# A change to a kernel

A Trainium2 kernel in raw Bass. Each change is traced through the code before it is run; then its result is given, and at the end why.

## The inputs

From the reference program:

~~~python
D_MODEL = 1024
BATCH = 1
SEQ = 256
DEPTH = 2
GRID_W = 64
CTX_LEN = 256
HEAD_DIM = 64
N_HEADS_TOTAL = D_MODEL // HEAD_DIM
A_HEADS = N_HEADS_TOTAL // 2
A_KV_HEADS = A_HEADS // 4
A_REP = A_HEADS // A_KV_HEADS
B_HEADS = N_HEADS_TOTAL // 4
C_HEADS = N_HEADS_TOTAL // 4
DIFF_DIM = HEAD_DIM // 2
WIN_H_MAX = 8
WIN_W = 16
Q_BLOCK = 128
FFN_DIM = ((8 * D_MODEL // 3 + 127) // 128) * 128
ROPE_THETA = 10000.0
EPS = 1e-6
IN_SIZES = (A_HEADS * HEAD_DIM, A_KV_HEADS * HEAD_DIM, A_KV_HEADS * HEAD_DIM,
            B_HEADS * HEAD_DIM, B_HEADS * HEAD_DIM, B_HEADS * HEAD_DIM,
            C_HEADS * HEAD_DIM, C_HEADS * HEAD_DIM, C_HEADS * HEAD_DIM)
IN_COLS = A_HEADS * HEAD_DIM + 2 * A_KV_HEADS * HEAD_DIM + 3 * B_HEADS * HEAD_DIM + 3 * C_HEADS * HEAD_DIM
N_META = 16
BLOCK = 128
N_PAD = BLOCK - N_META
FOX_HEADS = 8
FOX_HEAD_DIM = D_MODEL // 16
FOX_WIDTH = FOX_HEADS * FOX_HEAD_DIM
GLA_HEADS = 4
GLA_WIDTH = D_MODEL // 2
GLA_DK = GLA_DV // 2
def setup_inputs(seed=0):
    out = dict(first_inputs(seed))
    for name, value in second_inputs(seed + 1).items():
        if name != "x":
            out[name + "_2"] = value
    return out
def setup_inputs(seed=0):
    import zlib
    import numpy as np
    out = dict(_drawn_inputs(seed))
    spreads = {}
    factors = {'g_norm1': 8.0,
     'gq_a': 8.0,
     'gk_a': 8.0,
     'gq_b': 8.0,
     'gk_b': 8.0,
     'rpb_b': 8.0,
     'gq_c': 8.0,
     'gk_c': 8.0,
     'lambda_q1': 6.446,
     'lambda_k1': 5.477,
     'lambda_q2': 5.983,
     'lambda_k2': 3.208,
     'g_subln': 22.815,
     'g_norm2': 5.505,
     'conv_b': 5.971,
     'g_gla_out_2': 95.966,
     'g_post_ffn1_2': 24.032,
     'g_pre_ffn2_2': 22.549,
     'g_post_ffn2_2': 45.577,
     'w_alpha_up_2': 4.149,
     'b_alpha_2': 8.0,
     'b_f_2': 64.0,
     'g_pre_ffn1_2': 8.0,
     'g_pre_mix_2': 8.0,
     'g_post_mix_2': 26.657}
    for name, (base, spread) in spreads.items():
        noise = np.random.default_rng([zlib.crc32(name.encode()), seed]).standard_normal(out[name].shape)
        drawn = base * np.exp(spread * noise) if base else spread * noise
        out[name] = __import__('jax').numpy.asarray(drawn.astype(out[name].dtype))
    for name, factor in factors.items():
        out[name] = (out[name] * factor).astype(out[name].dtype)
    return out
~~~

## The kernel

This version passes the check below. Parts that the changes do not touch are left out, as marked.

~~~python
import math
from contextlib import ExitStack
import numpy as np
import concourse.bass as bass
from concourse import mybir
F32 = mybir.dt.float32
F32R = mybir.dt.float32r
I32 = mybir.dt.int32
ALU = mybir.AluOpType
ACT = mybir.ActivationFunctionType
AX = mybir.AxisListType
P = 128
D = 1024
KT = D // P
FT = 22
TX = 256
TC = 256
T1 = TX + TC
NMETA = 16
T2 = NMETA + TX
EPS = 1e-6
NEG = -1e30
RING = 4
CH = KT * P
ADA_RING = 4
AHEAD = 3
GROUP = 3
# ... lines 28 to 35 left out
FIRST_GV, FIRST_FV, FIRST_FQK, FIRST_GR, FIRST_GATE = 5, 9, 13, 21, 25
# ... lines 37 to 71 left out
        self.name, self.source, self.n, self.tiles, self.n0, self.g0 = name, source, n, tiles, n0, g0
# ... lines 73 to 84 left out
    for name, source, n, tiles in spec:
# ... lines 86 to 96 left out
def build_program(nc, io):
# ... lines 98 to 100 left out
    with ctx:
        top = [0]
        def sb(name, shape, dtype=F32, at=None):
            size = 4 * int(np.prod(shape[1:]))
            size = -(-size // 32) * 32
            if at is None:
                at = top[0]
                top[0] += size
            return nc.alloc_sbuf_tensor_at(name, [P] + list(shape[1:]), dtype, offset=base + at)
        slab_bytes = 212832
        slab = ctx.enter_context(nc.sbuf_tensor("slab", [P, slab_bytes // 4], F32))
        base = nc.sbuf_base - slab_bytes if nc.sbuf_base >= slab_bytes else 0
        xT = sb("xT", [P, KT, T1])
        hH = sb("hH", [P, KT, T1], F32R)
        hL = sb("hL", [P, KT, T1], F32R)
# ... lines 116 to 118 left out
        ident = sb("ident", [P, P])
        ones = sb("ones", [P, P])
        cols = sb("cols", [P, n_rows])
        eps_col = sb("eps_col", [P, 1])
        mod = sb("mod", [P, NADA, 2])
        amod = sb("amod", [P, 2, KT, 2])
# ... lines 125 to 130 stand in the diff
        arena = top[0]
        actH = sb("actH", [P, FT, T1], F32R)
        actL = sb("actL", [P, FT, T1], F32R)
        ffn_top = top[0]
        conv = sb("conv", [P, 2, 2, T1])
        act32 = sb("act32", [P, 2, T1])
        first_top = top[0]
        top[0] = ffn_top
        nsq0 = sb("nsq0", [P, KT, T2])
        nrstd0 = sb("nrstd0", [P, 3, T2])
        assert top[0] <= first_top
        top[0] = arena
        nsq = sb("nsq", [P, KT, T1])
        nh32 = sb("nh32", [P, KT, T1])
        nrstd = sb("nrstd", [P, 2, T1])
        ada_raw = sb("ada_raw", [P, ADA_RING, CH])
        ada_rows = sb("ada_rows", [P, 2, 4 * P])
# ... lines 148 to 171 stand in the diff
        silu_pad = sb("silu_pad", [P, KT, 32])
        assert top[0] <= slab_bytes, top[0]
        top[0] = arena
        actH2 = sb("actH2", [P, FT, T2], F32R)
# ... lines 176 to 180 left out
        keep = top[0]
# ... lines 182 to 184 left out
        norm2_top = top[0]
        top[0] = keep
        foxHL = nc.alloc_sbuf_tensor_at("foxHL", [P, 8, T2], F32R, offset=base + keep)
        qk2 = sb("qk2", [P, 12, T2])
        glaH = nc.alloc_sbuf_tensor_at("glaH", [P, 4, T2], F32R, offset=base + top[0])
        glaL = nc.alloc_sbuf_tensor_at("glaL", [P, 4, T2], F32R, offset=base + top[0] + 16 * T2)
# ... lines 191 to 196 left out
        top[0] = arena
# ... lines 198 to 217 left out
        top[0] = fox_at
# ... lines 219 to 224 left out
        top[0] = max(mix_top, norm2_top, shared_top)
        assert top[0] <= slab_bytes, top[0]
        ps = ctx.enter_context(nc.psum_tensor("ps", [P, 8, BANK], F32))
        def sem(name):
            return ctx.enter_context(nc.semaphore(name))
# ... lines 230 to 247 left out
        act_chain = sem("act_chain")
        dve_chain = sem("dve_chain")
        consts_set = sem("consts_set")
# ... lines 251 to 256 stand in the diff
        mod_ready = sem("mod_ready")
        sq_ready = sem("sq_ready")
        ss_ready = sem("ss_ready")
# ... lines 260 to 267 left out
        head_ss = sem("head_ss")
        head_ln = sem("head_ln")
        head_rs = sem("head_rs")
        head_n = sem("head_n")
# ... lines 272 to 277 stand in the diff
        pair_exp = sem("pair_exp")
        pair_inv = sem("pair_inv")
        pair_scaled = sem("pair_scaled")
        pair_pt = sem("pair_pt")
# ... lines 282 to 358 left out
        before = None
# ... lines 360 to 377 left out
        def segments(n):
            if n.T == T1:
                return ((0, TX, 0, X0, X0), (TX, TC, 1, 0, 0))
            return ((0, TX, 0, X0, 0),)
        def xs(k):
            return xT[:, k, X2:T1]
        class PairStep:
            def __init__(self, l, n, idx, qt, m, ends):
# ... lines 386 to 388 left out
                self.nk, self.k0 = (T1, 0) if qt < 2 else (TC, TX)
                self.opens, self.closes = m == 0, p < 6 or m == 1
                self.first, self.last = qt == 0 and m == 0, ends
                q0 = qt * P
                self.q, self.k, self.bias, self.v = [], [], [], []
# ... lines 394 to 412 stand in the diff
            out, tiles = [], 4 if l == 0 else 2
            for idx, p in enumerate(PAIRS):
                maps = 2 if p >= 6 else 1
                for qt in range(tiles):
                    for m in range(maps):
                        out.append(PairStep(l, len(out), idx, qt, m, qt == tiles - 1 and m == maps - 1))
            assert len(out) == PAIR_STEPS[l]
            return out
        class FoxStep:
            def __init__(self, l, i):
                self.i, self.g, self.p, self.qt = i, FOX_STEPS * l + i, i // 3, i % 3
                self.q0, self.m = TILES2[self.qt]
                self.nk = self.q0 + self.m
        def fox_step(l, i):
            return FoxStep(l, i) if 0 <= i < FOX_STEPS else None
        def head_tiles(l):
            tq = T1 if l == 0 else TX
            return ([(8, 1, 0, 0, T1), (9, 3, 0, None, T1), (10, 3, 0, None, T1), (11, 5, 1, 1, T1), (12, 5, 1, 1, T1)]
                    + [(t, 0, 0, 0, tq) for t in range(4)] + [(4, 2, 0, None, tq), (5, 2, 0, None, tq)]
                    + [(6, 4, 1, 1, tq), (7, 4, 1, 1, tq)])
        N_HEADT = 13
# ... lines 434 to 436 left out
        N_ROPE = ropes_before[-1]
# ... lines 438 to 440 left out
        def roped_by(l, i):
            return N_ROPE * l + ropes_before[i] + 1
# ... lines 443 to 454 left out
        def _(sp):
# ... lines 456 to 461 left out
            for st in stages.values():
# ... lines 463 to 465 left out
                for s in steps(sp, st.n, 12 if down else RING):
                    slot = (st.n0 + s.k) % RING
                    sp.wait_ge(l_split, st.n0 + s.j + 1)
                    if down:
                        part = s.k % 3
                        size = DOWN_PARTS[part] * P
                        src = w[bass.ds(s.over(0, 3), 1), :, part * CH:part * CH + size].rearrange("o p c -> (o p) c")
                    else:
                        size = CH
                        src = w[bass.ds(s.j + first, 1)].rearrange("o p c -> (o p) c")
                    sp.dma_start(raw[:, slot, 0:size], src).then_inc(raw_loaded[slot], 16)
            sp.wait_ge(x_ready, 4 * 8 + 6)
            sp.dma_start(io["out"].rearrange("(k p) t -> p k t", p=P), xT[:, :, X0:T1]).then_inc(out_done, 16)
            sp.wait_ge(out_done, 16)
        @block.gpsimd
        def _(pool):
            pool.dma_start(ident[:], io["ident"]).then_inc(tables_loaded, 16)
            pool.dma_start(xT[:, :, X0:T1], io["xT"].rearrange("(k p) t -> p k t", p=P)).then_inc(x_loaded, 16)
            pool.dma_start(xT[:, :, 0:TC], io["ctxT"].rearrange("(k p) t -> p k t", p=P)).then_inc(x_loaded, 16)
            for l in range(2):
# ... lines 486 to 488 left out
                pool.dma_start(band[:], io["band"]).then_inc(attn_tables, 16)
# ... lines 490 to 507 left out
            for l in range(2):
                pool.wait_ge(y_ready, y_tiles[f"down1_{l}"] + 8)
                for dst, name in ((mask[:, T2 - P:T2], "causal"), (lmask[:], "lmask"), (wal[32:48], "wal%d" % l)):
                    src = io["w_alpha"][l].rearrange("r (t c) -> r t c", c=P) if name.startswith("wal") else io[name]
                    pool.dma_start(dst, src).then_inc(mix_tables, 16)
        @block.tensor
        def _(pe):
# ... lines 515 to 520 left out
            def first_group(st, high, low, base, src=(hH, hL)):
                tiles = [((st.n0 + c) % RING, (st.g0 + c) % 4) for c in range(GROUP)]
# ... lines 523 to 525 left out
                for k in range(KT):
                    pe.wait_ge(high, base + k + 1)
# ... lines 528 to 531 left out
                    pe.wait_ge(low, base + k + 1)
# ... lines 533 to 613 left out
            def norm(n):
                pe.wait_ge(sum_ready, n.idx + 1)
                pe.matmul(ps[:, 5, 0:n.T], ones[:], n.nrstd[:, 0, 0:n.T], start=True, stop=True).then_inc(ss_ready, 1)
# ... lines 617 to 619 left out
                pe.wait_ge(sq_ready, 8 * n.idx + 8)
                pe.matmul(ps[:, 5, 0:T2], ones[:], n.nsq[:, KT - 1, :], start=False, stop=True).then_inc(ss_ready, 1)
            def pair_attention(l):
                def scores(st):
# ... lines 624 to 637 stand in the diff
                    if st.g >= 1:
                        pe.wait_ge(even_copied, st.g)
                        pe.wait_ge(odd_copied, st.g)
                    for c in range(2):
                        for k0 in range(0, st.nk, P):
                            last = pe.transpose(ps[:, 4 + c, k0:k0 + P], probs[:, st.g % 4, c, k0:k0 + P], ident[:])
                    last.then_inc(pair_pt, 1)
                def values(st):
# ... lines 646 to 651 left out
                    for kt in range(st.nk // P):
                        for c in range(2):
                            last = pe.matmul(ps[64 * c:64 * c + 64, st.bank, st.qt * P:(st.qt + 1) * P],
                                             v_tok[:, st.k0 // P + kt, st.v[c]:st.v[c] + 64],
                                             probsT[:, st.g % 2, c, kt * P:(kt + 1) * P],
                                             start=st.opens and kt == 0, stop=st.closes and kt == st.nk // P - 1)
# ... lines 658 to 679 left out
            for l in range(2):
# ... lines 681 to 686 left out
                else:
                    pe.wait_ge(silu_c_ready, 1)
# ... lines 689 to 702 left out
                tiles = head_tiles(l)
                def head_sums(i):
                    _, _, size, _, T = tiles[i]
                    if i == 0:
                        pe.wait_ge(head_tables, 32 * (l + 1))
                    pe.wait_ge(head_sq, N_HEADT * l + i + 1)
                    if i:
                        pe.wait_ge(head_ln, N_HEADT * l + i)
                    pe.matmul(ps[:, 4, 0:T], blocks[:, size, :], hsq[:, i % 2, 0:T], start=True, stop=True).then_inc(head_ss, 1)
                def rotated(i):
                    if tiles[i][3] is None:
                        return
                    pe.wait_ge(head_n, N_HEADT * l + i + 1)
                    if ropes_before[i]:
                        pe.wait_ge(roped, roped_by(l, i) - 1)
                    pe.matmul(ps[:, 5, 0:TX], blocks[:, 2, :], qk[:, tiles[i][0], 0:TX], start=True, stop=True).then_inc(rot_ready, 1)
                def after_values(i):
                    if i == 0:
                        head_sums(N_HEADT - 1)
                    if i < 2:
                        rotated(N_HEADT - 2 + i)
                for i in range(N_HEADT):
                    st, s, bank, (_, _, _, _, T) = head_chunk(l, i)
# ... lines 726 to 728 left out
                    for k in range(KT):
                        if i == 0:
                            pe.wait_ge(h_ready, 8 * split_before[n.idx] + k + 1)
                        last = product(ps[:, bank, 0:T], *tile_w(slot, k), hH[:, k, 0:T], hL[:, k, 0:T], k == 0, k == KT - 1)
                    last.then_inc(chunk_used, 1)
                    if i >= 1:
                        head_sums(i - 1)
                    if i >= 2:
                        rotated(i - 2)
# ... lines 738 to 750 stand in the diff
                feature_major(S[f"up{l}"], tq, n=n, after=None if l else next_ada)
                down(S[f"down{l}"], tq, (actH, actL), pair0[f"up{l}"])
                if l == 0:
                    pe.wait_ge(ada_row_ready, 2 * ADA_GROUPS)
                    turn_rows(7, ADA_GROUPS - 1, ada_next_rows)
            def mix(l):
# ... lines 757 to 831 left out
                def cross():
                    pe.wait_ge(xlev_ready, 8 * l + 1)
                    pe.wait_ge(lev_read, 8 * l + 1)
                    for h in range(4):
                        p0, t = (h % 2) * 64, h // 2
                        k0 = edge[p0:p0 + 64, 0, t, 0:NMETA]
# ... lines 838 to 842 left out
                def gla_values(h):
                    half, t, hs = h % 2, h // 2, slice(h * P, (h + 1) * P)
# ... lines 845 to 924 left out
        def _(act):
            links = [0]
            def link(ins):
                links[0] += 1
                ins.then_inc(act_chain, 1)
                act.wait_ge(act_chain, links[0])
            def split(st, s, ahead=AHEAD):
                base = st.n0 + ahead
# ... lines 933 to 935 left out
                act.wait_ge(raw_loaded[slot], s.over(base, RING) * 16 + 16)
                act.wait_ge(chunk_used, base + s.j + 1)
                act.activation(wh[:, slot, :], raw[:, slot, :], ACT.Copy).then_inc(h_split, 1)
            def wait_tile(st, s, last=None):
                act.wait_ge(chunk_used, RING + st.n0 + (s.j if last is None else last) + 1)
            def norm(n):
                T = n.T
                for k in range(KT):
                    act.activation(n.nsq[:, k, 0:T], xT[:, k, T1 - T:T1], ACT.Square, scale=D ** -0.5).then_inc(sq_ready, 1)
                act.activation(lam[:, 7:8], eps_col[:], ACT.Sqrt)
                act.wait_ge(ss_ready, n.idx + 1)
                act.activation(n.rstd, ps[:, 5, 0:T], ACT.Sqrt, bias=eps_col[:]).then_inc(root_ready, 1)
                base = 8 * split_before[n.idx]
                for k in range(KT):
                    act.wait_ge(t_ready, base + k + 1)
                    for t0, tn, c, _, _ in segments(n):
                        ins = act.activation(hH[:, k, t0:t0 + tn], n.nh32[:, k, t0:t0 + tn], ACT.Identity,
                                             bias=mod[:, (24 if n.which else 0) + k, c:c + 1])
                    ins.then_inc(hh_ready, 1)
            def root(n):
                act.wait_ge(ss_ready, n.idx + 1)
                act.activation(n.rstd, ps[:, 5, 0:T2], ACT.Ln, bias=eps_col[:]).then_inc(ln_ready, 1)
                act.wait_ge(ln_ready, n.idx - 3)
                act.activation(n.rstd, n.rstd, ACT.Exp, scale=-0.5).then_inc(root_ready, 1)
            def gained(n, k):
                act.activation(hH[:, k, 0:T2], xs(k), ACT.Copy, scale=col(n.which, n.layer, k)).then_inc(hh_ready, 1)
# ... lines 962 to 971 left out
            def pair_attention(l):
# ... lines 973 to 975 left out
                def copy_even(st):
# ... lines 977 to 979 left out
                    act.activation(probsT[:, st.g % 2, 0, 0:st.nk], ps[:, 4, 0:st.nk], ACT.Copy).then_inc(even_copied, 1)
                def exps(st):
# ... lines 982 to 984 left out
                    for c in range(2):
                        last = act.activation(probs[:, st.g % 4, c, 0:st.nk], ps[:, 2 * (st.g % 2) + c, 0:st.nk], ACT.Exp,
                                              bias=hmax[:, st.g % 2, c:c + 1], accum_out=hsum[:, st.g % 4, c:c + 1])
                    last.then_inc(pair_exp, 1)
                def round_pair(st):
                    act.wait_ge(pair_pv, st.g + 1)
                    act.activation(hH[:, st.p, 0:tq], ps[:, st.bank, 0:tq], ACT.Copy).then_inc(pair_h, 1)
# ... lines 992 to 1000 left out
                for i in range(n + 7):
                    if 3 <= i < n + 3:
                        copy_even(run[i - 3])
                    if 7 <= i < n + 7 and run[i - 7].last and run[i - 7].diff:
                        st = run[i - 7]
                        act.wait_ge(diff_ms, 2 * l + st.idx + 1)
                        act.activation(crs, ps[:, st.bank, 0:tq], ACT.Ln, bias=eps_col[:]).then_inc(diff_ln, 1)
# ... lines 1008 to 1018 left out
                    if 8 <= i and i - 8 < n and run[i - 8].last and run[i - 8].diff:
                        st = run[i - 8]
                        act.wait_ge(diff_n, 2 * l + st.idx + 1)
                        act.activation(hH[:, st.p, 0:tq], csum[:, 0:tq], ACT.Copy).then_inc(diff_h, 1)
            def silus(st, p0):
                def round_act(s, back, j):
                    act.wait_ge(act32_ready, p0 + j + 1)
                    act.activation(actH2[:, bass.ds(j, 1), :].rearrange("p a t -> p (a t)"), act32b[:, back % 2, :],
                                   ACT.Copy).then_inc(actH_ready, 1)
                for s in steps(act, st.n, RING, peel=1):
# ... lines 1029 to 1032 left out
                    if s.k % 2 == 0:
                        act.wait_ge(bank_free[bank], s.over(st.g0, 4) + 2)
                        act.activation(silu2[:, (s.k // 2) % 2, :], silu2[:, (s.k // 2) % 2, :], ACT.Silu).then_inc(silu_ready, 1)
# ... lines 1036 to 1038 left out
            def values_to_sbuf(st, dst, tiles, after):
                for which, (j, w) in enumerate(groups(st)):
# ... lines 1041 to 1043 left out
                    for i in range(w):
                        bank, t0, tn = (st.g0 + j + i) % 4, i * 2, min(4 // w, tiles - i * 2)
                        act.activation(dst[:, t0:t0 + tn, j * P:(j + w) * P],
                                       ps[:, bank, 0:tn * w * P].rearrange("p (t c) -> p t c", c=w * P),
                                       ACT.Copy).then_inc(bank_free[bank], 1)
                    after(which)
            def mix(l):
# ... lines 1051 to 1054 left out
                for ci in range(MIX):
# ... lines 1056 to 1073 left out
                    if 0 <= i < 8:
                        act.wait_ge(vt_psum, 8 * l + i + 1)
                        dst, j = gv if i < 4 else fv, i % 4
                        act.activation(dst[0:NMETA, 0, j * P:(j + 1) * P], ps[0:NMETA, 2 + i % 2, 0:P], ACT.Copy)
                        act.activation(dst[:, 1:3, j * P:(j + 1) * P],
                                       ps[:, 2 + i % 2, P:3 * P].rearrange("p (t c) -> p t c", c=P),
                                       ACT.Copy).then_inc(vt_copied, 1)
# ... lines 1081 to 1094 left out
                    if 0 <= h < 4 and odd:
# ... lines 1096 to 1098 left out
                        act.activation(grs[:], ps[:, 7, 0:T2], ACT.Ln, bias=eps_col[:]).then_inc(gla_ln, 1)
                        act.wait_ge(gla_ln, 4 * l + h + 1)
                        act.activation(grs[:], grs[:], ACT.Exp, scale=-0.5).then_inc(gla_rs, 1)
                    if ci == Z_AT + 1:
# ... lines 1103 to 1114 left out
                        act.activation(z2[:, 1], z2[:, 2], ACT.Ln, bias=1.0).then_inc(z_ln, 1)
# ... lines 1116 to 1134 left out
                    if u:
                        act.wait_ge(fox_max, u.g + 1)
                        for c in range(2):
                            w = sp[0:u.m, u.i % 3, c, 0:u.nk]
                            last = act.activation(w, w, ACT.Exp, bias=hmax[0:u.m, u.i % 2, c:c + 1], scale=-1.0,
# ... lines 1140 to 1142 left out
                    if 0 <= p < 4 and rest == 0:
                        act.wait_ge(fox_pv, FOX_STEPS * l + 3 * p + 3)
                        act.activation(foxHL[:, p, :], ps[:, 6, 0:T2], ACT.Copy).then_inc(fox_h, 1)
                    if ci == SILU_AT:
                        act.wait_ge(mix_evicted, MIX * l + FIRST_GATE)
                        act.activation(gr[:], gr[:], ACT.Silu).then_inc(gr_silu, 1)
                    if ci == SILU_AT + 2:
                        act.wait_ge(gla_m, l + 1)
                        act.wait_ge(fox_pv, FOX_STEPS * (l + 1))
                        act.activation(glaH[:], gsb[:], ACT.Copy).then_inc(gla_h, 1)
                    if ci == MIX - 5:
                        sigmoids(0, 4)
                        sigmoids(4, 8)
                    if ci == MIX - 3:
                        sigmoids(8, 12)
                    if ci == MIX - 1:
# ... lines 1159 to 1166 stand in the diff
                if l == 0:
                    act.wait_ge(x_loaded, 32)
                else:
                    act.wait_ge(x_ready, 16)
                norm(norms["n1", l])
                tq = T1 if l == 0 else TX
# ... lines 1173 to 1176 left out
                tiles = head_tiles(l)
                def head_root(i):
                    g, T = N_HEADT * l + i, tiles[i][4]
                    act.wait_ge(head_ss, g + 1)
                    if i >= 2:
                        act.wait_ge(head_n, g - 1)
# ... lines 1183 to 1191 stand in the diff
                    split(st, s)
                    wait_tile(st, s)
                    if i >= 2:
                        act.wait_ge(head_ss, N_HEADT * l + i - 1)
# ... lines 1196 to 1208 stand in the diff
                norm(norms["n2", l])
                act.wait_ge(h_ready, 8 * (2 * l + 2))
                st = S[f"up{l}"]
                p0 = pair0[f"up{l}"]
                def round_act(back, j):
                    act.wait_ge(act32_ready, p0 + j + 1)
                    act.activation(actH[:, bass.ds(j, 1), 0:tq].rearrange("p a t -> p (a t)"), act32[:, back % 2, 0:tq],
                                   ACT.Copy).then_inc(actH_ready, 1)
                for s in steps(act, st.n, RING, peel=1):
# ... lines 1218 to 1224 left out
                    act.activation(conv[:, r, part, 0:tq], ps[:, bank, 0:tq], ACT.Identity,
                                   bias=cols[:, bass.ds(pair + b, 1)],
                                   scale=cols[:, bass.ds(pair + tap, 1)]).then_inc(conv_mid, 1)
                    if part == 1:
# ... lines 1229 to 1231 left out
                        act.activation(conv[:, r, 1, 0:tq], conv[:, r, 1, 0:tq], ACT.Silu).then_inc(silu_ready, 1)
# ... lines 1233 to 1246 left out
            for l in range(2):
# ... lines 1248 to 1273 left out
                for s in steps(act, 4, RING):
                    split(st, s)
                    for o in range(2):
                        t = 2 * s.k + o
                        act.wait_ge(merge_y, 8 * l + t + 1)
                        act.activation(actH2[:, t, :], y2[:, t, :], ACT.Copy).then_inc(merge_h, 1)
# ... lines 1280 to 1297 left out
        def _(dve):
            links = [0]
            def link(ins):
                links[0] += 1
                ins.then_inc(dve_chain, 1)
                dve.wait_ge(dve_chain, links[0])
            def split(st, s, ahead=AHEAD):
                base = st.n0 + ahead
# ... lines 1306 to 1308 left out
                dve.wait_ge(h_split, base + s.j + 1)
                dve.tensor_tensor(wl[:, slot, :], raw[:, slot, :], wh[:, slot, :].bitcast(F32),
                                  ALU.subtract).then_inc(l_split, 1)
# ... lines 1312 to 1317 left out
            def add_square(n):
                k = summed.get(n.idx, 0) + 1
                summed[n.idx] = k
                T = n.T
                dve.wait_ge(sq_ready, 8 * n.idx + k + 1)
                ins = dve.tensor_tensor(n.nrstd[:, 0, 0:T], n.nsq[:, 0, 0:T] if k == 1 else n.nrstd[:, 0, 0:T],
# ... lines 1324 to 1354 left out
            def rest(n, k):
                dve.wait_ge(hh_ready, 8 * split_before[n.idx] + k + 1)
                dve.scalar_tensor_tensor(hL[:, k, 0:T2], xs(k), col(n.which, n.layer, k), hH[:, k, 0:T2].bitcast(F32), ALU.mult,
                                         ALU.subtract).then_inc(h_ready, 1)
            def norm(n, before_scale=None):
                T = n.T
# ... lines 1361 to 1366 left out
                base = 8 * split_before[n.idx]
                for k in range(KT + 2):
                    if k < KT:
                        for t0, tn, c, x0, r0 in segments(n):
                            ins = dve.scalar_tensor_tensor(n.nh32[:, k, t0:t0 + tn], xT[:, k, x0:x0 + tn],
# ... lines 1372 to 1374 left out
                    if k >= 2:
                        j = k - 2
                        dve.wait_ge(t_ready, base + j + 1)
                        dve.wait_ge(hh_ready, base + j + 1)
                        for t0, tn, c, _, _ in segments(n):
                            ins = dve.scalar_tensor_tensor(hL[:, j, t0:t0 + tn], n.nh32[:, j, t0:t0 + tn],
# ... lines 1381 to 1406 left out
            def pair_attention(l):
# ... lines 1408 to 1411 left out
                for i in range(n + 7):
                    if 9 <= i and i - 9 < n and run[i - 9].last and run[i - 9].diff:
                        st = run[i - 9]
                        dve.wait_ge(diff_h, 2 * l + st.idx + 1)
                        dve.tensor_tensor(hL[:, st.p, 0:tq], csum[:, 0:tq], hH[:, st.p, 0:tq].bitcast(F32),
                                          ALU.subtract).then_inc(diff_l, 1)
# ... lines 1418 to 1427 left out
                    if 3 <= i < n + 3:
# ... lines 1429 to 1432 left out
                        dve.tensor_copy(probsT[:, st.g % 2, 1, 0:st.nk], ps[:, 5, 0:st.nk]).then_inc(odd_copied, 1)
                    if 5 <= i < n + 5 and run[i - 5].last and not run[i - 5].diff:
                        st = run[i - 5]
                        dve.wait_ge(pair_h, 6 * l + st.idx - 1)
                        dve.tensor_tensor(hL[:, st.p, 0:tq], ps[:, st.bank, 0:tq], hH[:, st.p, 0:tq].bitcast(F32),
                                          ALU.subtract).then_inc(pair_l, 1)
# ... lines 1439 to 1443 left out
            def mix(l):
# ... lines 1445 to 1524 left out
                def evict(ci):
                    bank = (st.g0 + ci) % 4 if ci < 4 else ci % 2
                    dve.wait_ge(chunk_used, RING + st.n0 + ci + 1)
                    src, scale = ps[:, bank, 0:T2], 1.0
                    if ci == 0:
                        dst = small[:]
                    elif ci < FIRST_GV:
                        dst, scale = qk2[:, 7 + ci, :], 0.125 if ci < 3 else 1.0
                    elif ci < FIRST_FQK:
# ... lines 1534 to 1536 left out
                        dst = vtmp[:, i % 2, :]
                    elif ci < FIRST_GR:
                        p, key = divmod(ci - FIRST_FQK, 2)
                        dst, scale = qk2[:, p + 4 * key, :], 1.0 if key else 0.125
                    elif ci < FIRST_GATE:
                        dst = gr[:, ci - FIRST_GR, :]
                    else:
                        dst = gates[:, ci - FIRST_GATE, :]
                    dve.scalar_tensor_tensor(dst, src, scale, rstd_mix[:], ALU.mult, ALU.mult).then_inc(mix_evicted, 1)
                for ci in range(MIX):
# ... lines 1547 to 1601 left out
                    if 0 <= p < 4 and rest == 0:
                        dve.wait_ge(fox_h, 4 * l + p + 1)
                        dve.tensor_tensor(foxHL[:, 4 + p, :], ps[:, 6, 0:T2], foxHL[:, p, :].bitcast(F32),
                                          ALU.subtract).then_inc(fox_l, 1)
# ... lines 1606 to 1608 left out
                    if ci == SILU_AT + 3:
                        dve.wait_ge(gla_h, l + 1)
                        dve.tensor_tensor(glaL[:], gsb[:], glaH[:].bitcast(F32), ALU.subtract).then_inc(gla_l, 1)
# ... lines 1612 to 1632 left out
            for l in range(2):
# ... lines 1634 to 1642 left out
                def modulation():
# ... lines 1644 to 1656 left out
                    for w, name in ((0, "g_norm1"), (1, "g_norm2")):
                        r = row[name, l]
                        last = dve.scalar_tensor_tensor(amod[:, w], mod[:, 24 * w + 8:24 * w + 16, :], 1.0,
                                                        cols[:, r:r + KT].unsqueeze(2).to_broadcast([P, KT, 2]), ALU.add,
                                                        ALU.mult)
                    link(last)
# ... lines 1663 to 1667 left out
                tiles = head_tiles(l)
                def head_scaled(i):
                    t, gcol, _, _, T = tiles[i]
                    dve.wait_ge(head_rs, N_HEADT * l + i + 1)
                    dve.scalar_tensor_tensor(qk[:, t, 0:T], qk[:, t, 0:T], qgain[:, gcol:gcol + 1], hrs[:, i % 2, 0:T],
                                             ALU.mult, ALU.mult).then_inc(head_n, 1)
                def head_roped(i):
                    t, which = tiles[i][0], tiles[i][3]
                    if which is None:
                        return
                    b = ropes_before[i] % 2
                    dve.wait_ge(rot_ready, roped_by(l, i))
# ... lines 1680 to 1688 stand in the diff
                        head_scaled(i - 1)
                    if i == N_HEADT - 1:
                        dve.wait_ge(attn_tables, 16 * 5 * (l + 1))
                        for qt in range(2):
                            v = bias_b[:, qt]
                            last = dve.tensor_tensor(v, v, band[:].unsqueeze(1).to_broadcast([P, 4, TX]), ALU.min)
                        last.then_inc(bias_ready, 1)
                for i, (j, w) in enumerate(groups(S[f"v{l}"])):
                    for c in range(w):
                        split(S[f"v{l}"], Step(0, j + c, RING))
                    if i < 2:
# ... lines 1700 to 1706 stand in the diff
                st = S[f"up{l}"]
                p0 = pair0[f"up{l}"]
                segs = tq // TX
                def rest_act(back, j):
                    dve.wait_ge(actH_ready, p0 + j + 1)
                    one = (slice(None), bass.ds(j, 1), slice(0, tq))
                    dve.tensor_tensor(actL[one].rearrange("p a t -> p (a t)"), act32[:, back % 2, 0:tq],
                                      actH[one].rearrange("p a t -> p (a t)").bitcast(F32), ALU.subtract).then_inc(actL_ready, 1)
                for s in steps(dve, st.n, RING, peel=1):
# ... lines 1716 to 1725 left out
                    dve.scalar_tensor_tensor(y[:, :, 1:TX], v[:, :, 0:TX - 1], cols[:, bass.ds(pair + w0, 1)],
                                             y[:, :, 1:TX], ALU.mult, ALU.add).then_inc(conv_tap, 1)
                    dve.wait_ge(conv_tap, g + 1)
                    ins = dve.scalar_tensor_tensor(y[:, :, 0:TX - 1], v[:, :, 1:TX], cols[:, bass.ds(pair + w0 + 88, 1)],
# ... lines 1730 to 1752 left out
            for l in range(2):
                def ffn(which):
# ... lines 1755 to 1757 left out
                    def rest_act(back, j):
                        dve.wait_ge(actH_ready, p0 + j + 1)
                        one = (slice(None), bass.ds(j, 1), slice(0, T2))
                        dve.tensor_tensor(actL2[one].rearrange("p a t -> p (a t)"), act32b[:, back % 2, :],
                                          actH2[one].rearrange("p a t -> p (a t)").bitcast(F32),
                                          ALU.subtract).then_inc(actL_ready, 1)
# ... lines 1764 to 1792 left out
                def merged_rest(t):
                    dve.wait_ge(merge_h, 8 * l + t + 1)
                    dve.tensor_tensor(actL2[:, t, :], y2[:, t, :], actH2[:, t, :].bitcast(F32),
                                      ALU.subtract).then_inc(merge_l, 1)
                for st, half in ((S[f"foxo_{l}"], 0), (S[f"glao_{l}"], 1)):
                    for s in steps(dve, 4, RING):
                        split(st, s)
                        wait_tile(st, s)
                        for o in range(2):
# ... lines 1802 to 1804 left out
                            dve.wait_ge(gate_sig, 5 * l + (2 if half == 0 else 3 if t < 4 else 4 if t < 6 else 5))
# ... lines 1806 to 1826 left out
def constant_tables():
    f = np.float32
    def angles(dim):
        half = dim // 2
# ... lines 1831 to 1848 left out
    band = np.tile(np.where(inside, f(3e38), f(NEG)), (2, 4)).astype(f)
# ... lines 1850 to 1860 left out
def laid_out(a):
# ... lines 1862 to 1866 left out
    for l in range(2):
        rows += [block(a["b_ada"][l]), block(a["g_norm1"][l]), block(a["g_norm2"][l]), block(a["conv_w"][l]),
                 block(a["conv_b"][l])]
        for name in ("gq_a", "gk_a", "gq_b", "gk_b", "gq_c", "gk_c", "g_subln"):
            v = a[name][l]
            rows.append(np.tile(v, P // v.size)[None])
# ... lines 1873 to 1885 left out
    qk = np.concatenate([w[:, :, 0:512], w[:, :, 768:1024], w[:, :, 1536:1792], w[:, :, 512:640], w[:, :, 1024:1280],
# ... lines 1887 to 1908 left out
def kernel(**inputs):
# ... lines 1910 to 1914 left out
    for name, a in {**laid_out(given), **constant_tables()}.items():
        a = np.ascontiguousarray(a)
        arrays[f"in_{name}"] = a
        io[name] = nc.dram_tensor(f"in_{name}", a.shape, mybir.dt.from_np(a.dtype), kind="ExternalInput").ap()
    io["out"] = nc.dram_tensor("out_x", (D, TX), F32, kind="ExternalOutput").ap()
# ... lines 1920 to 1922 left out
~~~

## The check

Each version is built for the chip and then run in the instruction-level simulator with its race detector on. The run must end, and the outputs must be finite and agree with the reference within bounds. A version can fail by a data race, a semaphore race, a deadlock, NaN or inf, wrong values, a read of memory that it has not written, or a refusal by the build. The simulator fills memory that was never written with NaN and refuses most reads of bytes that still belong to an earlier tile. The race detector takes semaphore waits and drains, with what follows from them, as order. Queue order serves between TensorE's matmuls and transposes, except in the row-tile case below; on another engine it does not order a compute instruction's write after an earlier compute instruction's read, whatever the distance. It also counts as data races, when nothing orders them, two engines on one PSUM bank and 32-partition quadrant, reads included; two matmuls from different row tiles of one tiling mode into one bank and quadrant; and two Pool instructions in which different Q7 cores both read or both write the same 16 partitions, the cores being counted from each operand's start partition. A wait on an engine's compute instruction covers its earlier compute instructions. Most reads of SBUF or PSUM bytes last written under another tensor's name are refused, padding included.

## Change 1, to the kernel above

~~~diff
--- before.py
+++ after.py
@@ -125,6 +125,7 @@
         qgain = sb("qgain", [P, 8])
         lam = sb("lam", [P, 8])
         ada_sel = sb("ada_sel", [P, 2])
+        silu_c = sb("silu_c", [P, KT, 2])
         hmax = sb("hmax", [P, 2, 2])
         hsum = sb("hsum", [P, 4, 2])
         hinv = sb("hinv", [P, 4, 2])
@@ -148,24 +149,28 @@
         top[0] = arena
         rows_in = sb("rows_in", [P, n_rows // P, P])
         top[0] = arena
+        qkL = nc.alloc_sbuf_tensor_at("qkL", [P, 13, T1], F32R, offset=base + top[0])
         qk = sb("qk", [P, 13, T1])
-        ka_swap = sb("ka_swap", [P, T1])
+        swapH = sb("swapH", [P, T1], F32R)
+        swapL = sb("swapL", [P, T1], F32R)
         v_tok = sb("v_tok", [P, 4, 640])
         bias_b = sb("bias_b", [P, 2, 4, TX])
-        band = sb("band", [P, TX])
+        csum = nc.alloc_sbuf_tensor_at("csum", [P, T1], F32, offset=base + top[0])
         rope = sb("rope", [P, 4, TX])
         blocks = sb("blocks", [P, 3, P])
         rtmp = sb("rtmp", [P, 2, 2, TX])
         probs_at = top[0]
         probs = sb("probs", [P, 4, 2, T1])
         probsT = sb("probsT", [P, 2, 2, T1])
-        csum = sb("csum", [P, T1])
+        qkH = sb("qkH", [P, 13, T1], F32R)
+        pair_top = top[0]
         top[0] = probs_at
         hln = sb("hln", [P, 2, T1])
         hsq = sb("hsq", [P, 2, T1])
         hrs = sb("hrs", [P, 2, T1])
-        attn_top = top[0]
-        shared_top = max(first_top, attn_top)
+        band = sb("band", [P, TX])
+        assert top[0] <= pair_top and pair_top <= slab_bytes, (top[0], pair_top)
+        shared_top = first_top
         top[0] = shared_top
         ada_next = sb("ada_next", [P, CH])
         ada_next_rows = sb("ada_next_rows", [P, 4 * P])
@@ -251,6 +256,7 @@
         cols_psum = sem("cols_psum")
         cols_ready = sem("cols_ready")
         silu_c_ready = sem("silu_c_ready")
+        pad_set = sem("pad_set")
         lam_prod = sem("lam_prod")
         lam_sum = sem("lam_sum")
         lam_exp = sem("lam_exp")
@@ -272,6 +278,8 @@
         rot_ready = sem("rot_ready")
         roped = sem("roped")
         swap_ready = sem("swap_ready")
+        qk_high = sem("qk_high")
+        qk_low = sem("qk_low")
         bias_ready = sem("bias_ready")
         pair_s = sem("pair_s")
         pair_max = sem("pair_max")
@@ -394,19 +402,19 @@
                 for c in range(2):
                     r0, n = 64 * c, 64
                     if p < 4:
-                        keys, tile = (qk[:, 8, :] if p // 2 == c else ka_swap), p
+                        keys, tile = [h[:, 8, :] for h in (qkH, qkL)] if p // 2 == c else [swapH, swapL], p
                         self.v.append(64 * (p // 2))
                     elif p < 6:
-                        keys, tile = qk[:, 5 + p, :], p
+                        keys, tile = [h[:, 5 + p, :] for h in (qkH, qkL)], p
                         self.v.append(P + 64 * (2 * (p - 4) + c))
                         if qt < 2:
                             self.bias.append(bias_b[:, qt, 2 * (p - 4) + c, :])
                     else:
-                        keys, tile = qk[:, 5 + p, :], p
+                        keys, tile = [h[:, 5 + p, :] for h in (qkH, qkL)], p
                         self.v.append(384 + 64 * (2 * (p - 6) + c))
                         r0, n = r0 + 32 * m, 32
-                    self.q.append(qk[r0:r0 + n, tile, q0:q0 + P])
-                    self.k.append(keys[r0:r0 + n, self.k0:self.k0 + self.nk])
+                    self.q.append([h[r0:r0 + n, tile, q0:q0 + P] for h in (qkH, qkL)])
+                    self.k.append([h[r0:r0 + n, self.k0:self.k0 + self.nk] for h in keys])
         PAIRS = (6, 7, 0, 1, 2, 3, 4, 5)
         PAIR_STEPS = (40, 20)
         def pair_steps(l):
@@ -624,14 +632,13 @@
                     if st.g >= 2:
                         pe.wait_ge(pair_exp, st.g - 1)
                     b = 2 * (st.g % 2)
-                    for half in range(st.nk // TX):
-                        k0 = half * TX
+                    for qi, ki in ((0, 0), (0, 1), (1, 0)):
                         for c in range(2):
-                            last = pe.matmul(ps[:, b + c, k0:k0 + TX], st.q[c], st.k[c][:, k0:k0 + TX], start=True, stop=True)
-                        if half == 0 and st.bias:
-                            for c in range(2):
-                                last = pe.matmul(ps[:, b + c, 0:TX], ident[:], st.bias[c], start=False, stop=True,
-                                                 skip_group_check=True)
+                            last = pe.matmul(ps[:, b + c, 0:st.nk], st.q[c][qi], st.k[c][ki], start=not (qi or ki), stop=qi == 1)
+                    if st.bias:
+                        for c in range(2):
+                            last = pe.matmul(ps[:, b + c, 0:TX], ident[:], st.bias[c], start=False, stop=True,
+                                             skip_group_check=True)
                     last.then_inc(pair_s, 1)
                 def turn(st):
                     pe.wait_ge(pair_scaled, st.g + 1)
@@ -738,13 +745,14 @@
                 token_major(S[f"v{l}"], [t * P for t in range(4)], after_values)
                 for t in range(5):
                     pe.wait_ge(*after_tile(S[f"v{l}"], t))
-                pe.wait_ge(roped, N_ROPE * (l + 1))
-                pe.wait_ge(head_n, N_HEADT * (l + 1))
+                pe.wait_ge(qk_low, N_HEADT * (l + 1))
                 pe.wait_ge(swap_ready, l + 1)
                 pe.wait_ge(bias_ready, l + 1)
                 pair_attention(l)
                 pe.wait_ge(pair_l, 6 * (l + 1))
                 pe.wait_ge(diff_l, 2 * (l + 1))
+                if l == 0:
+                    pe.wait_ge(silu_c_ready, 2)
                 feature_major(S[f"out{l}"], tq, peel=1 - l, after=None if l else next_ada_first)
                 n = norms["n2", l]
                 norm(n)
@@ -1159,8 +1167,8 @@
                         sigmoids(12, 14)
                 sigmoids(14, 16)
             act.wait_ge(cols_ready, 1)
-            act.activation(silu_pad[:, :, 0:2], cols[:, 0:16].rearrange("p (s k) -> p k s", s=2),
-                           ACT.Silu).then_inc(silu_c_ready, 1)
+            link(act.activation(silu_c[:], cols[:, 0:16].rearrange("p (s k) -> p k s", s=2), ACT.Silu))
+            act.activation(silu_pad[:, :, 0:2], silu_c[:], ACT.Copy).then_inc(silu_c_ready, 1)
             for l in range(2):
                 act.wait_ge(lam_sum, l + 1)
                 act.activation(lam[:, 2:4], ps[:, 6, 0:2], ACT.Exp).then_inc(lam_exp, 1)
@@ -1183,9 +1191,17 @@
                     act.activation(hln[:, i % 2, 0:T], ps[:, 4, 0:T], ACT.Ln, bias=eps_col[:]).then_inc(head_ln, 1)
                     act.wait_ge(head_ln, g + 1)
                     act.activation(hrs[:, i % 2, 0:T], hln[:, i % 2, 0:T], ACT.Exp, scale=-0.5).then_inc(head_rs, 1)
+                def head_high(i):
+                    t, turned, T = tiles[i][0], tiles[i][3], tiles[i][4]
+                    act.wait_ge(head_n, N_HEADT * l + i + 1)
+                    if turned is not None:
+                        act.wait_ge(roped, roped_by(l, i))
+                    act.activation(qkH[:, t, 0:T], qk[:, t, 0:T], ACT.Copy).then_inc(qk_high, 1)
                 def after_values(i):
                     if i == 0:
                         head_root(N_HEADT - 1)
+                    if i < 2:
+                        head_high(N_HEADT - 2 + i)
                 act.preload_act_table_set("natural_log_exp_and_others")
                 for i in range(N_HEADT):
                     st, s, bank, (t, _, _, _, T) = head_chunk(l, i)
@@ -1196,13 +1212,20 @@
                     act.activation(hsq[:, i % 2, 0:T], ps[:, bank, 0:T], ACT.Square).then_inc(head_sq, 1)
                     act.activation(qk[:, t, 0:T], ps[:, bank, 0:T], ACT.Copy).then_inc(bank_free[bank], 1)
                     if i == 4:
-                        act.wait_ge(roped, N_ROPE * l + 1)
-                        act.activation(ka_swap[0:64, :], qk[64:128, 8, :], ACT.Copy)
-                        act.activation(ka_swap[64:128, :], qk[0:64, 8, :], ACT.Copy).then_inc(swap_ready, 1)
+                        act.wait_ge(qk_low, N_HEADT * l + 1)
+                        for dst, src in ((swapH, qkH), (swapL, qkL)):
+                            act.activation(dst[0:64, :], src[64:128, 8, :], ACT.Copy)
+                            last = act.activation(dst[64:128, :], src[0:64, 8, :], ACT.Copy)
+                        last.then_inc(swap_ready, 1)
                     if i >= 1:
                         head_root(i - 1)
+                    if i >= 2:
+                        head_high(i - 2)
                 values_to_sbuf(S[f"v{l}"], v_tok, 4, after_values)
                 pair_attention(l)
+                if l == 0:
+                    act.wait_ge(pad_set, 1)
+                    act.activation(silu_pad[:, :, 0:2], silu_c[:], ACT.Copy).then_inc(silu_c_ready, 1)
                 for s in steps(act, 8, RING):
                     split(S[f"out{l}"], s)
                 act.wait_ge(x_ready, 8 * (2 * l + 1))
@@ -1680,9 +1703,15 @@
                     dve.tensor_tensor(rtmp[:, b, 0], qk[:, t, 0:TX], rope[:, 2 * which], ALU.mult)
                     link(dve.tensor_tensor(rtmp[:, b, 1], ps[:, 5, 0:TX], rope[:, 2 * which + 1], ALU.mult))
                     dve.tensor_tensor(qk[:, t, 0:TX], rtmp[:, b, 0], rtmp[:, b, 1], ALU.add).then_inc(roped, 1)
+                def head_low(i):
+                    t, T = tiles[i][0], tiles[i][4]
+                    dve.wait_ge(qk_high, N_HEADT * l + i + 1)
+                    dve.tensor_tensor(qkL[:, t, 0:T], qk[:, t, 0:T], qkH[:, t, 0:T].bitcast(F32), ALU.subtract).then_inc(qk_low, 1)
                 for i in range(N_HEADT):
                     st, s, _, _ = head_chunk(l, i)
                     split(st, s)
+                    if i >= 3:
+                        head_low(i - 3)
                     if i >= 2:
                         head_roped(i - 2)
                     if i >= 1:
@@ -1700,7 +1729,12 @@
                         head_roped(N_HEADT - 2 + i)
                     if i == 0:
                         head_scaled(N_HEADT - 1)
+                    if i < 2:
+                        head_low(N_HEADT - 3 + i)
+                head_low(N_HEADT - 1)
                 pair_attention(l)
+                if l == 0:
+                    dve.memset(silu_pad[:], 0.0).then_inc(pad_set, 1)
                 tq = T1 if l == 0 else TX
                 add_gated(S[f"out{l}"], l, 16, tq, RING)
                 norm(norms["n2", l])
~~~

### Trace

1. The hunks in order.
- Adds `silu_c` [P,8,2] (64 bytes) below `arena`.
- Layout: `qkL` shares bytes with `qk`; `ka_swap` becomes `swapH`/`swapL`; `csum` lies on `rope`; `qkH` follows `probsT`; `band` moves behind `hrs` in the probs range; `shared_top = first_top`.
- New semaphores `pad_set`, `qk_high`, `qk_low`.
- `PairStep` holds high/low operand pairs.
- `scores`: three F32R products per map over `st.nk`, then bias.
- PE waits: `qk_low` replaces `roped` and `head_n`; `silu_c_ready` 2 before `out0`.
- ACT: `silu_c`, `head_high`, two swaps, refill of `silu_pad`.
- DVE: `head_low`, memset of `silu_pad`.

2. Layout in bytes from `arena`. qk/qkL 0–26624, swaps to 30720, v_tok to 40960, bias_b to 49152, rope to 53248 (csum 49152–51200), blocks to 54784, rtmp to 58880. probs ends at 75264, probsT at 83456, qkH at 110080. hln, hsq, hrs take 12288 and band 1024, so that overlay ends at 72192, inside probs. first_top is 2·45056+8192+4096 = 102400. ada_next ends at 106496, ada_next_rows at 108544, silu_pad at 109568. Thus `pair_top` is the new maximum, 512 above silu_pad's end.

3. Does it fit 212832? xT, hH, hL take 49152. The omitted ring allocations, if raw, wh and wl at 16384 each, bring 98304; ident and ones 1024. The small tensors, with silu_c and `mod` at 48 columns, are about 800. That leaves about 2624 bytes for `cols`; 640 rows take 2560, giving arena 102688 and pair_top 212768. The visible rows (16 plus 247 per layer, with lambda and second-block gains) come to a little over 600, rounded to 640. `n_rows` is computed in omitted lines, so this is a narrow fit, not a proven one.

4. Is `qkL` over `qk` safe? `head_low` reads `qk[:, t, 0:T]` and writes the same elements of `qkL`, one instruction, same positions. The Trainium skill gives `tensor_tensor` no 2-port mode, so no half-way write occurs. Other readers of qk tile t: PE `rotated`, finished before `dve.wait_ge(rot_ready...)`; ACT `head_high`, finished before `dve.wait_ge(qk_high, N_HEADT * l + i + 1)`. Later readers use `qkL`. In layer 1, ACT writes each range of qk before it is read, and q tiles use only 0:TX in both names. No stale-name read arises.

5. DVE read after its own write: the roped value goes DVE to ACT (`roped` or `head_n` wait) and back by `qk_high`. That return orders both the read and the in-place write after the earlier DVE reads.

6. First trips. i=0 is tile 8. DVE trip 1 scales it; PE trip 2 rotates after head_n 1; DVE trip 2 ropes, roped 1; ACT trip 2 runs `head_high(0)`, qk_high 1; DVE trip 3 runs `head_low(0)` before roping and scaling, qk_low 1; ACT trip 4 waits qk_low 1 and swaps. Up to `head_low(0)`, DVE trip 3 needs of ACT only qk_high 1 and the trip-3 split, both already issued. No cycle.

7. Middle trip i=8: ACT ends in `head_high(6)`. Tile entry 6 has `which` 0, so it waits on DVE's `head_roped(6)` in DVE trip 8. DVE first needs qk_high for entry 5, from ACT trip 7, then rot_ready. PE reaches rotated(6) after head_sums(7), whose head_sq came from ACT trip 7. Closed.

8. Tail. ACT trip 12 makes high 10. In after_values(0), root 12 is followed by high 11; DVE group 0 runs roped 11, scaled 12, low 10. DVE roped 11 depends on PE rotated 11, after head_sums(12), whose head_sq came from trip 12. In after_values(1) ACT high 12 waits roped 12; DVE group 1 supplies it and then low 11. `head_low(N_HEADT - 1)` ends the run at 13(l+1), the PE wait value. Each entry gets exactly one increment. The groups' omitted internals are not altered.

9. Do the removed PE waits lose anything? Each qk_low follows qk_high, which follows head_n and, for turned tiles, roped. The last qk_low covers all of them.

10. Scores. Pairs (0,0),(0,1),(1,0): start only on the first, stop on the last, one bank of at most 512 columns per c. The bias then adds onto set bits in 0:TX. No later start clears them, unlike a half loop placed after the bias. The omitted product is low times low, which is negligible. Operands start at partitions 0, 32, 64 or 96; c uses separate banks, and all three products for a given c use the same row tile. Widths 512 and 256 fit a moving operand.

11. Swaps: `src[64:128, 8, :]` reads T1 columns, all written since tile 8 has T=T1 in both layers. A high part rounded once is unchanged by a second Copy. ACT's read of its own qkH is ordered by qk_low. PE waits `swap_ready`, on the last of four.

12. Overlays. `band` is read by DVE's minimum before its pair_attention; exps writes probs after a DVE maximum, which covers it. csum over rope: rope's last read precedes qk_low 13, which PE waits for before any score, and difference values follow PE results. Band and rope refill in layer 1 under omitted pool waits; both band's old place and its new one lay in actL, so a wait for the end of down0 serves both.

13. silu_pad lies in qkH tile 12, columns 128 to 255. ACT overwrites it in layer 0 after the first modulation. The restoration: DVE memset after its pair_attention, whose pair_h and diff waits imply all score reads finished; `act.wait_ge(pad_set, 1)`; Copy of silu_c; PE waits silu_c_ready 2. All 32 columns are rewritten under the name. silu_c itself is written once, linked before its first read, and outside the arena, so a table switch to Silu in mid-kernel is not needed.

14. ada_next and ada_next_rows also lie in qkH, tiles 9 to 12. Could the first DMA into ada_next start before attention ends? Its issue and wait are in omitted lines. The printed users are `next_ada_first` in out0 and `next_ada` in up0, both after attention; rows are written from those. A prefetch without a wait would be a race against ACT's qkH writes. The printed code does not settle it.

15. conv, act32 and actL under qkH are written in up0, after out0 has followed attention. Layer 1 writes qkH after x_ready of layer 0. Closed.

16. Forecast: no printed line shows a fault. The riskiest new access is the in-place `qkL` write, closed by the `qk_high` wait. The open risks are the unseen ada_next load (a race) and, behind it, the narrow space. A pass is expected, with moderate certainty.

Verdict before the run: it passes the check (chance of passing: 66 in 100).

### Result

The version passed the check. It also gave the right result on a Trainium2 chip.

## Why change 1 passed

A near version read memory that it had not written, or went out of bounds:

~~~text
RuntimeError: Attempt to read data for sbuf tensor silu_pad_98 (id: 56) accessed memory that's potentially conflicting with
  - qkH_91 (line 109, 
~~~

From that version to this one:

~~~diff
--- before.py
+++ after.py
@@ -126,4 +126,5 @@
         lam = sb("lam", [P, 8])
         ada_sel = sb("ada_sel", [P, 2])
+        silu_c = sb("silu_c", [P, KT, 2])
         hmax = sb("hmax", [P, 2, 2])
         hsum = sb("hsum", [P, 4, 2])
@@ -256,4 +257,5 @@
         cols_ready = sem("cols_ready")
         silu_c_ready = sem("silu_c_ready")
+        pad_set = sem("pad_set")
         lam_prod = sem("lam_prod")
         lam_sum = sem("lam_sum")
@@ -750,4 +752,6 @@
                 pe.wait_ge(pair_l, 6 * (l + 1))
                 pe.wait_ge(diff_l, 2 * (l + 1))
+                if l == 0:
+                    pe.wait_ge(silu_c_ready, 2)
                 feature_major(S[f"out{l}"], tq, peel=1 - l, after=None if l else next_ada_first)
                 n = norms["n2", l]
@@ -1164,6 +1168,6 @@
                 sigmoids(14, 16)
             act.wait_ge(cols_ready, 1)
-            act.activation(silu_pad[:, :, 0:2], cols[:, 0:16].rearrange("p (s k) -> p k s", s=2),
-                           ACT.Silu).then_inc(silu_c_ready, 1)
+            link(act.activation(silu_c[:], cols[:, 0:16].rearrange("p (s k) -> p k s", s=2), ACT.Silu))
+            act.activation(silu_pad[:, :, 0:2], silu_c[:], ACT.Copy).then_inc(silu_c_ready, 1)
             for l in range(2):
                 act.wait_ge(lam_sum, l + 1)
@@ -1220,4 +1224,7 @@
                 values_to_sbuf(S[f"v{l}"], v_tok, 4, after_values)
                 pair_attention(l)
+                if l == 0:
+                    act.wait_ge(pad_set, 1)
+                    act.activation(silu_pad[:, :, 0:2], silu_c[:], ACT.Copy).then_inc(silu_c_ready, 1)
                 for s in steps(act, 8, RING):
                     split(S[f"out{l}"], s)
@@ -1727,4 +1734,6 @@
                 head_low(N_HEADT - 1)
                 pair_attention(l)
+                if l == 0:
+                    dve.memset(silu_pad[:], 0.0).then_inc(pad_set, 1)
                 tq = T1 if l == 0 else TX
                 add_gated(S[f"out{l}"], l, 16, tq, RING)
~~~

The new `qkH` spans bytes 83456 to 110080 from `arena`. `silu_pad` spans 108544 to 109568, inside `qkH` tile 12, and layer 0's out and up stages still use it for the next modulation through `next_ada_first` and `next_ada`. In layer 0, `head_high(4)`, whose entry in `head_tiles` is tile 12, therefore destroys the padded vector.

This version restores it after attention. DVE runs `dve.memset(silu_pad[:], 0.0).then_inc(pad_set, 1)`, which rewrites all the bytes under that name. ACT waits for `pad_set`, then copies from `silu_c`, which lies below `arena` and is never overlaid. PE takes `pe.wait_ge(silu_c_ready, 2)` before `feature_major(S[f"out{l}"]...`.

The near version filled the two columns of `silu_pad` once, directly from `cols`, and had none of these lines. Its message names a read of `silu_pad_98` conflicting with `qkH_91`: likely the modulation products that read the pad after `qkH` had overwritten it. The deciding rule is the stated check: most reads of bytes last written under another tensor's name are refused. In the kernel before the change, `silu_pad` began at the same place, but attention ended at byte 84480, so only placement protected it. The memset is needed besides the two copied columns, since the pad has 32 and the name covers them all.

The trace in hindsight. Step 13 decided the case: it found the overlay and named the memset, both waits and the copy. It has one false number, "tile 12, columns 128 to 255". Tile 12 begins at 108032, so the pad's bytes 108544 to 109568 are columns 128 to 383. All of them are hit, because tile 12 has T = 512 in layer 0.

Step 3 guessed the ring allocations and `n_rows`; the build's acceptance settles the fit. Step 14 rested on left-out lines for the `ada_next` load; the clean run settles that doubt for the simulator's race detector. The correct chip result shows the right output there but does not prove that order. The other sums, recounted, hold.

To carry over. When a new buffer grows over the arena, compare its end with every long-lived tensor placed there. If one is still read later, check that it is wholly rewritten under its own name, padding included, after the overlay's last use and before that read.
